# A change to a kernel

A Trainium2 kernel in Tile. Each change is traced through the code before it is run; then its result is given, and at the end why.

## The inputs

From the reference program:

~~~python
D_MODEL = 1024
BATCH = 1
SEQ = 512
DEPTH = 2
A_HEADS = 8
A_KV_GROUPS = 2
A_HEAD_DIM = 64
CMP_BLOCK = 32
CMP_STRIDE = 16
SLC_BLOCK = 64
SLC_TOPK = 16
N_LOCAL_BLOCKS = 2
WINDOW = 512
NSA_Q_BLOCK = 64
FORCE_SCORE = 1e9
B_HEADS = 8
Q_LORA = 256
KV_LORA = 128
NOPE_DIM = 64
ROPE_DIM = 32
V_DIM = 64
ROPE_THETA = 10000.0
Q_BLOCK = 128
C_HEADS = 8
C_HEAD_DIM = 64
C_WIDTH = C_HEADS * C_HEAD_DIM
DECAY_LORA = 64
AAA_LORA = 64
GATE_LORA = 128
GN_EPS = 64e-5
N_BUCKETS = 32
MAX_DISTANCE = 128
D_FF = 2816
CONV_WIDTH = 3
EPS = 1e-6
A_Q = A_HEADS * A_HEAD_DIM
A_KV = A_KV_GROUPS * A_HEAD_DIM
A_GATE = 3 * A_HEADS
A_COLS = A_Q + 6 * A_KV + A_GATE
B_COLS = Q_LORA + KV_LORA + ROPE_DIM
C_COLS = 3 * C_WIDTH + DECAY_LORA + AAA_LORA + GATE_LORA
MERGE_COLS = 3 * D_MODEL
IN_COLS = A_COLS + B_COLS + C_COLS + MERGE_COLS
A_OUT = A_HEADS * A_HEAD_DIM
B_OUT = B_HEADS * V_DIM
C_OUT = C_WIDTH
MIX_WIDTH = A_OUT + B_OUT + C_OUT
~~~

The reference program's inputs, by name, type and shape:

~~~text
x: float32 [1, 512, 1024]
c: float32 [1, 1024]
rel_bias: float32 [32, 8]
ada_w: float32 [2, 1024, 6144]
ada_b: float32 [2, 6144]
norm_gain: float32 [2, 4, 1024]
w_in: float32 [2, 1024, 6584]
nsa_cmp_pos: float32 [2, 2, 32, 64]
nsa_cmp_w1: float32 [2, 2, 2048, 64]
nsa_cmp_w2: float32 [2, 2, 64, 64]
mla_q_norm: float32 [2, 256]
mla_kv_norm: float32 [2, 128]
mla_w_uq: float32 [2, 256, 768]
mla_w_ukv: float32 [2, 128, 1024]
rwkv_mu: float32 [2, 1792]
rwkv_w0: float32 [2, 512]
rwkv_a0: float32 [2, 512]
rwkv_k_k: float32 [2, 512]
rwkv_k_a: float32 [2, 512]
rwkv_w2: float32 [2, 64, 512]
rwkv_a2: float32 [2, 64, 512]
rwkv_g2: float32 [2, 128, 512]
rwkv_r_k: float32 [2, 8, 64]
rwkv_ln: float32 [2, 2, 512]
w_branch: float32 [2, 1536, 1024]
w_out: float32 [2, 1024, 1024]
ffn_up: float32 [2, 1024, 5632]
ffn_conv_w: float32 [2, 3, 5632]
ffn_conv_b: float32 [2, 5632]
ffn_down: float32 [2, 2816, 1024]
~~~

## The kernel

This version passes the check below. Parts that the changes do not touch are left out, as marked.

~~~python
import math
import numpy as np
import concourse.bass as bass
from concourse import mybir
import concourse._compat as _compat
FT = mybir.dt.float32
FR = mybir.dt.float32r
AF = mybir.ActivationFunctionType
OP = mybir.AluOpType
AX = mybir.AxisListType
L = 2
S = 512
D = 1024
# ... lines 14 to 36 left out
KP_IND = 256
# ... lines 38 to 46 left out
KP_N = KP_MC + 4 * 32
class Ev:
    def __init__(self):
        self.deps = None
class Op:
    __slots__ = ("engs", "nbytes", "cols")
    def __init__(self, engs, nbytes=0, cols=0.0):
        self.engs = engs
        self.nbytes = nbytes
        self.cols = cols
# ... lines 57 to 94 left out
    def find(self, n, cls, ready, job=None):
# ... lines 96 to 166 left out
class Task:
# ... lines 168 to 170 left out
    def ready(self):
# ... lines 172 to 177 left out
class Sched:
# ... lines 179 to 187 left out
        self.cur = None
# ... lines 189 to 191 left out
    def spawn(self, gen, prio=5, name=""):
        k = Task()
        k.gen, k.prio, k.name = gen, prio, name
        k.deps = [(self.now, None)]
        k.base = None
        k.done = Ev()
        if name == "gemm":
            self.fill = k
        k.seq = self.nseq
        self.nseq += 1
        self.tasks.append(k)
        if self.cur is not None:
            k.deps = list(self.cur.deps)
        self._step(k, None)
        return k.done
    def set(self, ev):
        ev.deps = list(self.cur.deps)
    def free_at(self):
        return max([t if g is None else t + FREE for t, g in self.cur.deps])
    def fork(self):
        k = self.cur
        if k.base is None:
            k.base = (list(k.deps), [])
        k.base[1].extend(k.deps)
        k.deps = list(k.base[0])
    def join(self):
        k = self.cur
        k.deps = _merge(k.deps + k.base[1])
        k.base = None
    def _step(self, k, val):
        prev, self.cur = self.cur, k
# ... lines 223 to 228 left out
        self.cur = prev
# ... lines 230 to 257 left out
    def run(self):
        while self.tasks:
# ... lines 260 to 303 left out
            _, k, e, c, st = best
# ... lines 305 to 339 left out
    return ap.tensor.name.startswith("ps")
def _ptr(*a):
    return 61.0 * sum(x is not None and not isinstance(x, float) for x in a)
class Kern:
    def __init__(self, nc, tc, A, dump=None):
        self.nc, self.tc, self.A = nc, tc, A
        self.sch = Sched()
        self.dump = dump or {}
    def pe(self, mms):
        cost = cols = 0.0
        for out, lhsT, rhs, st, sp in mms:
            n, m = _fsz(rhs), _fsz(lhsT)
            if lhsT.dtype == FR:
                cost += max(n / 2.4, m / 1.2) + 3
                cols += n * lhsT.shape[0] * min(m, 128) / 16384
            else:
                c = max(n / 0.6, m / 0.684)
                if m <= 64:
                    c = (n / 0.6 + 47) / 2 if n > 16 else 53
                cost += c
                cols += 4 * n * lhsT.shape[0] * min(m, 128) / 16384
        yield Op([("PE", cost)], cols=cols)
        for out, lhsT, rhs, st, sp in mms:
            self.nc.tensor.matmul(out, lhsT, rhs, start=st, stop=sp)
# ... lines 364 to 368 left out
    def act(self, out, in_, func, bias=0.0, scale=1.0, accum=None):
        ps = _psum(in_)
        np_ = (accum is not None) + (not isinstance(bias, float)) + (not isinstance(scale, float))
        yield Op([("ACT", 0.833 * _fsz(in_) + (52 if ps else 94) + 93 * np_)])
        kw = {}
        if accum is not None:
            kw["accum_out"] = accum
        self.nc.scalar.activation(out, in_, func, bias=bias, scale=scale, **kw)
# ... lines 377 to 379 left out
    def stt(self, out, a, s, b, op0, op1):
        yield Op([("DVE", 1.045 * _fsz(out) + 66 + _ptr(s))])
        self.nc.vector.scalar_tensor_tensor(out, a, s, b, op0, op1)
    def ts(self, out, a, s1, s2, op0, op1=None, psum=False):
        yield Op([("DVE", (1.045 if psum else 0.525) * _fsz(out) + 66 + _ptr(s1, s2))])
        if op1 is None:
            self.nc.vector.tensor_scalar(out, a, s1, None, op0)
        else:
            self.nc.vector.tensor_scalar(out, a, s1, s2, op0, op1)
# ... lines 389 to 391 left out
    def cp(self, out, in_, scale=None, only=None, psum=True):
# ... lines 393 to 418 left out
    def fork(self):
        self.sch.fork()
    def join(self):
        self.sch.join()
# ... lines 423 to 425 left out
    def dma(self, out, in_):
        nb = _fsz(out) * out.shape[0] * 4
        yield Op([("SP", 460.0)], nbytes=nb)
# ... lines 429 to 432 left out
    def pages(self, n=1, cls=None, job=None):
        i = yield Alloc(self.mem, n, cls, job)
        return i
# ... lines 436 to 439 left out
    def pfree(self, i, n=1):
        self.mem.give(i, n, self.sch.free_at())
    def pg(self, i, n=1):
        if i >= self.NF + self.NX:
            i -= self.NF + self.NX
            return self.ytile[:, i * 512:(i + n) * 512]
        if i >= self.NF:
            i -= self.NF
            return self.xtile[:, i * 512:(i + n) * 512]
        return self.arena[:, i * 512:(i + n) * 512]
# ... lines 450 to 452 left out
    def rfree(self, i, n=1):
        self.memr.give(i, n, self.sch.free_at())
# ... lines 455 to 462 left out
    def open_xy(self, w, dt):
        self.nx += 1
        pool = self.tc.tile_pool(name=f"{w}{self.nx}", bufs=1, side="left" if w == "x" else "right")
# ... lines 466 to 484 left out
    def bank(self, cls="c"):
        i = yield Alloc(self.banks, 1, cls)
        return i
    def bfree(self, i):
        self.banks.give(i, 1, self.sch.free_at())
# ... lines 490 to 492 left out
    def smfree(self, i, n=1):
        self.small.give(i, n, self.sch.free_at())
    def smt(self, i, n=1):
        return self.smallt[:, i * 16:(i + n) * 16]
    def kc(self, off, n):
        return self.kpack[:, off:off + n]
    def set(self, ev):
        self.sch.set(ev)
    def spawn(self, gen, prio=5, name=""):
        return self.sch.spawn(gen, prio, name)
    def stream_load(self, chunks):
        for ch in chunks:
# ... lines 505 to 516 left out
        for ch in chunks:
# ... lines 518 to 531 left out
    def stream_lo(self, chunks):
        for ch in chunks:
# ... lines 534 to 537 left out
            else:
                self.raws.give(ch["raw"], 1, self.sch.free_at())
            self.set(ch["ready"])
    def chunk(self, src, n):
        ch = {"src": src, "n": n, "loaded": Ev(), "hid": Ev(), "ready": Ev()}
        self.chunks.append(ch)
        return ch
    def chunk_done(self, ch):
        if ch.get("xhl"):
            self.rfree(ch["hl"], 4)
        else:
            self.hls.give(ch["hl"], 1, self.sch.free_at())
    def ch_unit(self, chunk, base, nk, rhs_hi, rhs_lo, evac, prio=4, name=""):
# ... lines 551 to 558 left out
        return self.spawn(evac(b), prio, name)
    def first_units(self, units, h, evac):
        bs = []
        for half in range(2):
            for t in range(2 * half, 2 * half + 2):
                yield h["ev"][t]
            sl = slice(half * 256, half * 256 + 256)
            for u, (kind, idx, ch) in enumerate(units):
                if half == 0:
                    yield ch["ready"]
                    bs.append((yield from self.bank("g")))
                out = self.ps[bs[u]][:, sl]
                for k in range(8):
                    hi, lo = ch["hi"][:, k * 128:(k + 1) * 128], ch["lo"][:, k * 128:(k + 1) * 128]
                    rh, rl = h["hi"][:, k, sl], h["lo"][:, k, sl]
# ... lines 574 to 578 left out
    def start_units(self, units, h, evac):
        bs = {}
        for k in range(8):
            yield h["evk"][k]
            for u, (kind, idx, ch) in enumerate(units):
                if k < self.JOIN[u]:
                    continue
                if u not in bs:
                    yield ch["ready"]
# ... lines 588 to 594 left out
                if k == 7:
                    self.chunk_done(ch)
                    evac(idx, bs[u])
        self.sch.cool = True
    def tk_mms(self, out, lh, ll, wh, wl, first, last):
        return [(out, lh, wh, first, False), (out, lh, wl, False, False), (out, ll, wh, False, last)]
    MLA_PAR = 1
    NSA_PAR = 2
    RW_PAR = 2
    NSA_AFTER = True
    RW_JOB = 17
    BOOT = ("c x0 i x1 a0 p x2 a1 x3 a2 a3 w0 w1 a4 w2 a5 a6 a7 a8 w3 a9 a10 a11 w4 "
# ... lines 607 to 614 stand in the diff
    NF, NR, NX, NY, NRAW, NHL = 13, 30, 30, 8, 3, 3
    ZG_CAP = 9
    BANK_CAPS = {"c": 5, "g": 3, "k": 4, "p": 4, "f": 5, "p0": 2}
    ORDER = ("C12 C13 C0 C4 C8 C1 C5 C9 T1 T0 C2 C6 C10 Q0 K0 C3 C7 C11 Q1 K1 A6 A7 A4 A5 A0 A1 A2 A3 !go_mod2 "
             + " ".join(f"Z1{2 * i} Z1{2 * i + 1} B1{i}" for i in range(4)) + " "
             + " ".join(f"Z2{2 * i} Z2{2 * i + 1} B2{i}" for i in range(4)) + " !go_gt1 "
             + " ".join(f"Z0{2 * i} Z0{2 * i + 1} B0{i}" for i in range(4))).split()
    def run(self, out_ap):
        nc, tc = self.nc, self.tc
        self.out_ap = out_ap
        NRAW, NHL = self.NRAW, self.NHL
        NSM = 32
        with tc.tile_pool(name="sb", bufs=1) as sb, \
                tc.tile_pool(name="ps", bufs=1, space=bass.MemoryType.PSUM) as pp, \
# ... lines 629 to 637 left out
            self.cond = sb.tile([128, 8], FT, name="cond")
            self.ones = sb.tile([128, 128], FT, name="ones")
# ... lines 640 to 657 left out
            with tc.manual_schedule():
# ... lines 659 to 661 left out
                self.sch.run()
                self.ypool.__exit__(None, None, None)
                self.xpool.__exit__(None, None, None)
    def main(self):
# ... lines 666 to 668 left out
        for ch in self.chunks[self.NHL:self.N0]:
            ch["extra"] = ch["xhl"] = True
        self.init_ev = Ev()
        self.st0 = {}
        self.spawn(self.consts(), 2, "const")
        self.nv = [Ev() for _ in range(4)]
# ... lines 675 to 683 left out
    def ev(self, *key):
        if key not in self.EV:
            self.EV[key] = Ev()
        return self.EV[key]
    def init(self):
        s = yield from self.sm(1)
        yield from self.dma(self.cond, self.A["ccol"])
        t = self.smt(s)[:, 0:8]
        yield from self.act(t, self.cond, AF.Tanh, scale=0.5)
        yield from self.ts(t, t, 0.5, 0.5, OP.mult, OP.add)
        yield from self.tt(self.cond, self.cond, t, OP.mult)
        self.smfree(s)
        self.set(self.init_ev)
    def consts(self):
        yield from self.mset(self.ones, 1.0)
# ... lines 699 to 705 left out
    def boot(self):
        A, ev = self.A, self.ev
        self.boot_ada = []
        self.x0 = [None] * 4
        for tok in self.BOOT.split():
# ... lines 711 to 713 left out
            elif k == "a":
                assert i == len(self.boot_ada)
                self.boot_ada.append(self.ada_load(A["wada"][0, i // 4, i % 4], 0))
            elif k == "x":
                self.spawn(self.norm_first(i), 0, f"norm{i}")
            elif k == "i":
                self.spawn(self.load_to(self.kpack[:, 0:128], A["kpack"][:, 0:128], ev("ident")), 0, "const")
            elif k == "k":
                self.spawn(self.load_to(self.kpack[:, 128:], A["kpack"][:, 128:], ev("const")), 0, "const")
            elif k == "p":
                self.spawn(self.load_to(self.cpk[0], A["cpack"][0], ev("cols", 0)), 0, "const")
            elif k == "w":
                self.spawn(self.load_chunk(self.chunks[i]), 0, "load")
            elif k == "r":
# ... lines 728 to 732 left out
    def ada_load(self, src, prio=1):
        res = {}
        def go():
            res["r"] = yield from self.pages(2, None if prio else "ada")
            yield from self.dma(self.pg(res["r"], 2), src)
        return res, self.spawn(go(), prio, "adald")
    def ada(self):
        for blk in range(4):
            self.spawn(self.ada_block(0, blk, self.boot_ada[4 * blk:4 * blk + 4]), 1, "ada")
        for l in range(L):
            for blk in range(0 if l else 4, 12):
                if blk == 0:
                    yield self.ev("go_next", l - 1)
                elif blk == 4:
                    yield self.ev("go_mod2", l)
                elif blk == 8:
                    yield self.ev("go_gt1", l)
                elif blk == 10:
                    yield self.ev("go_gt2", l)
                yield from self.ada_block(l, blk)
# ... lines 753 to 796 stand in the diff
        if blk >= 8:
            which, half = divmod(blk - 8, 2)
            key = ("gt1", "gt2")[which]
            if half == 0:
                self.EV[(key + "p", l)] = yield from self.pages(2)
            gp = self.pg(self.EV[(key + "p", l)], 2)[:, half * 512:(half + 1) * 512]
            t = yield from self.pages(2)
# ... lines 804 to 810 stand in the diff
            self.pfree(t, 2)
            if half == 1:
                self.set(self.ev(key, l))
        else:
# ... lines 815 to 823 stand in the diff
            cb = CP_ADAB + 24 * which
            yield self.ev("cols", l)
            yield Op([("DVE", 72.0)])
            self.nc.vector.tensor_tensor(dst, two(o[:, 0:4]),
                                         two(self.cpk[l][:, cb:cb + 16])[:, :, 2 * s:2 * s + 2], OP.add)
            if onpe:
                yield Op([("DVE", 72.0)])
                self.nc.vector.tensor_tensor(dst, two(o[:, 4:8]), dst, OP.add)
            self.bfree(b)
            go = (CP_G2 if which else CP_G0) + 2 * s
# ... lines 834 to 840 stand in the diff
        p = yield from self.pages(3)
        oh = self.pg(p, 3)
        yield from self.dma(oh[0:32, 0:512], A["onehot"])
        yield from self.dma(oh[0:32, 512:520], A["rel_bias"])
        b = yield from self.bank()
        yield from self.pe([(self.ps[b][0:8, :], oh[0:32, 512:520], oh[0:32, 0:512], True, True)])
        rt = oh[0:8, 640:1280]
        yield from self.act(rt[:, 0:512], self.ps[b][0:8, :], AF.Copy, scale=-1.0)
        self.bfree(b)
        yield from self.mset(rt[:, 512:640], BIG)
        yield from self.dma(self.rtd, rt)
        r = self.rtd[0:1, 0:1]
        yield from self.dma(self.sbt, bass.AP(tensor=r.tensor, offset=r.offset, ap=[[0, 128], [1, 8 * 640]]))
# ... lines 854 to 856 left out
        for i in range(4):
# ... lines 858 to 861 left out
            for qt in range(4):
                j0 = 415 - 128 * qt
                n = min(31, (511 - j0) // 16 + 1)
                yield Op([("DVE", 2 * n * 1.045 + 66)])
                self.nc.vector.tensor_copy(Bc[:, qt, i:i + 5:4, 0:n], zv[:, :, j0:j0 + 16 * (n - 1) + 1:16])
# ... lines 867 to 871 left out
    def hT(self, l, which):
        key = ("hT", l, which)
        if key not in self.EV:
            self.EV[key] = {"ev": [Ev() for _ in range(4)], "evk": [Ev() for _ in range(8)], "alloc": None, "lock": False}
        return self.EV[key]
    def hT_alloc(self, l, which):
        h = self.hT(l, which)
        if h["alloc"] is None:
            if not h["lock"]:
                h["lock"] = True
                h["aev"] = Ev()
# ... lines 883 to 890 left out
    def norm_first(self, t):
# ... lines 892 to 896 left out
        st = self.smt(s)
        j = yield from self.pages(2, "junk")
        yield from self.act(self.pg(j, 2), xp, AF.Square, accum=st[:, 0:1])
        self.pfree(j, 2)
        yield from self.ts(st[:, 2:3], st[:, 0:1], D * 1e-6, None, OP.add)
        yield from self.rms(st[:, 4:5], st[:, 2:3], 1.0 / D, 0.0)
        for i in range(2):
            sl = slice(i * 512, (i + 1) * 512)
            self.fork()
            e = yield Op([("ACT", 613.0), ("DVE", 396.0)])
            if e == "ACT":
                self.nc.scalar.activation(xp[:, sl], xp[:, sl], AF.Copy, scale=st[:, 4:5])
            else:
                self.nc.vector.tensor_scalar(xp[:, sl], xp[:, sl], st[:, 4:5], None, OP.mult)
        self.join()
        self.smfree(s)
        self.set(self.nv[t])
    def pre_first(self):
        h = yield from self.hT_alloc(0, 0)
        sh, sc = self.adac[0][:, 0:8], self.adac[0][:, 8:16]
        def block(k):
# ... lines 918 to 928 left out
            self.fork()
            yield from self.act(hi, o, AF.Identity, bias=sh[:, k:k + 1], scale=sc[:, k:k + 1])
            self.fork()
            e = yield Op([("ACT", 664.0), ("DVE", 722.0)])
            if e == "ACT":
                self.nc.scalar.activation(fp, o, AF.Identity, bias=sh[:, k:k + 1], scale=sc[:, k:k + 1])
            else:
                self.nc.vector.tensor_scalar(fp, o, sc[:, k:k + 1], sh[:, k:k + 1], OP.mult, OP.add)
            self.join()
# ... lines 938 to 941 left out
        yield from self.par([block(k) for k in range(8)], 0, "preh")
        for t in range(4):
            self.pfree(self.x0[t], 2)
    def pre(self, l, which, t, x, evs=None):
        xp = self.pg(x, 2)
        s = yield from self.sm(1)
        st = self.smt(s)
        j = yield from self.pages(2)
        jp = self.pg(j, 2)
        for i in range(2):
            if evs is not None:
                yield evs[i]
            sl = slice(i * 512, (i + 1) * 512)
            yield from self.act(jp[:, sl], xp[:, sl], AF.Square, accum=st[:, i:i + 1])
        yield from self.ts(st[:, 2:3], st[:, 0:1], st[:, 1:2], D * 1e-6, OP.add, OP.add)
        yield from self.rms(st[:, 4:5], st[:, 2:3], 1.0 / D, 0.0)
        ev = []
        for i in range(2):
            sl = slice(i * 512, (i + 1) * 512)
            self.fork()
            yield from self.ts(jp[:, sl], xp[:, sl], st[:, 4:5], None, OP.mult)
            ev.append(Ev())
            self.set(ev[i])
        self.join()
        self.pfree(x, 2)
        self.smfree(s)
        sc = self.adac[l][:, (1 + 2 * which) * 8:(2 + 2 * which) * 8]
# ... lines 969 to 972 left out
        def half(i):
# ... lines 974 to 980 left out
            for k in range(4):
                kk = i * 4 + k
                self.fork()
                e = yield Op([("ACT", 344.0), ("DVE", 320.0)])
                src, dst = o[:, k * 128:(k + 1) * 128], fp[:, kk, :]
                if e == "ACT":
                    self.nc.scalar.activation(dst, src, AF.Identity, bias=sh[:, kk:kk + 1], scale=sc[:, kk:kk + 1])
                else:
                    self.nc.vector.tensor_scalar(dst, src, sc[:, kk:kk + 1], sh[:, kk:kk + 1], OP.mult, OP.add)
            self.join()
            self.bfree(b)
            ks = slice(i * 4, i * 4 + 4)
# ... lines 993 to 998 left out
        yield from self.dmp(f"h{l}_{which}_{t}", fp)
        self.pfree(f, 2)
        self.set(h["ev"][t])
    def post(self, l, which, t, done, banks):
        key = "gt1" if which == 0 else "gt2"
        s = yield from self.sm(1)
        st = self.smt(s)
# ... lines 1006 to 1023 left out
        yield from self.act(self.pg(q), self.ps[bB], AF.Square, accum=st[:, 1:2])
# ... lines 1025 to 1031 left out
        for i in (0, 1):
            sl = slice(i * 512, (i + 1) * 512)
# ... lines 1034 to 1041 left out
        cnt = self.EV.setdefault(("postcnt", l, which), [0])
# ... lines 1043 to 1054 left out
    def plan(self, l):
        A = self.A
        P = {"units": []}
# ... lines 1058 to 1101 left out
    def layer(self, l, units, nh):
        ev = self.ev
        st = {}
        self.st = st
# ... lines 1106 to 1123 left out
        left = []
        for kind, idx, ch in units:
# ... lines 1126 to 1131 left out
        for kind, idx, ch in units:
# ... lines 1133 to 1235 left out
        bank = {}
# ... lines 1237 to 1279 left out
        yield from self.cp(hi, self.ps[b], only="ACT")
# ... lines 1281 to 1313 left out
        yield from self.act(self.pg(p), self.ps[b], AF.Tanh, scale=0.5)
# ... lines 1315 to 1349 left out
        yield from self.act(pp, o, AF.Identity, bias=cw[:, CP_CB + f:CP_CB + f + 1], scale=w[2])
# ... lines 1351 to 1440 left out
        yield from self.cp(hi, f, only="ACT")
# ... lines 1442 to 1449 left out
    def evac_MQ(self, l, st, hf, i, b):
# ... lines 1451 to 1466 left out
        if i == 3:
            yield self.ev("qrp", l, hf, 2)
            a = self.pg(st["qr", 2])
            for j in range(4):
                sl = slice(32 * j, 32 * j + 32)
# ... lines 1472 to 1498 left out
    def soft_head(self, qk, mask_ap, scale, gate_ap, base, w):
# ... lines 1500 to 1514 left out
        prio = self.sch.cur.prio
        name = self.sch.cur.name
        yield from self.par([rows(qt) for qt in (3, 2, 1, 0)], prio, name)
        r = sm[:, 8:12]
        yield Op([("DVE", 100.0)])
        nc.vector.reciprocal(r, sm[:, 4:8])
        if gate_ap is not None:
            yield from self.tt(r, r, gate_ap, OP.mult)
        for qt in range(4):
            self.fork()
            dst = self.p_row(base, w, qt)
            yield from self.ts(dst, dst, sm[:, 8 + qt:9 + qt], None, OP.mult)
        self.join()
        def cols(grp):
# ... lines 1529 to 1532 left out
            for kt in grp:
                for qt in range(kt, 4):
                    trs.append((o[:, c:c + 128], self.p_blk(base, w, qt, kt), self.ident()))
# ... lines 1536 to 1538 left out
            for kt in grp:
                n = (4 - kt) * 128
                self.fork()
                yield from self.cp(self.p_col(base, w, kt), B3(o[:, c:c + n]))
                c += n
            self.join()
            self.bfree(b)
        yield from self.par([cols(g) for g in ((0,), (1,), (2, 3))], prio, name)
        self.smfree(s)
    def pv_list(self, bank_out, v_ap, base, w, first):
        return [(bank_out[:, kt * 128:512].rearrange("p (q c) -> p q c", c=128), v_ap(kt), self.p_col(base, w, kt),
                 first and kt == 0, False) for kt in range(4)]
    def mla(self, l, st):
# ... lines 1552 to 1555 left out
        for hf in range(2):
# ... lines 1557 to 1562 left out
            for i in range(2):
# ... lines 1564 to 1567 left out
                dn.append(self.spawn(self.mla_pair(l, st, hf, i), 2, f"mla{hf}{i}"))
# ... lines 1569 to 1572 left out
    def mla_head(self, l, st, hf, j, base, w):
        Q, K = self.pg(st["mQ", hf, j // 2] + j % 2), self.pg(st["mK", hf, j // 2] + j % 2)
        mk = self.pg(st["mmask"])
        yield from self.soft_head(
            lambda qt, n: [(Q[0:96, qt * 128:(qt + 1) * 128], K[0:96, 0:n])],
            lambda qt: mk[:, 384 - 128 * qt:512], 96.0 ** -0.5, None, base, w)
# ... lines 1579 to 1600 left out
    def compress(self, l, st):
# ... lines 1602 to 1609 left out
        b2 = yield from self.bank()
        o, o2 = self.ps[b], self.ps[b2]
        mms, mm2 = [], []
        for u in range(16):
            for j in range(2):
                U = self.pg(st["u", j], 2).rearrange("p (g t) -> p g t", g=2)
                lt = wp[:, j * 1024 + u * 64:j * 1024 + (u + 1) * 64]
                mms.append((o[64 * j:64 * j + 64, 0:62].rearrange("p (g n) -> p g n", g=2), lt,
                            U[:, :, 2 * u:2 * u + 16 * 30 + 1:16], u == 0, u == 15))
                mm2.append((o2[64 * j:64 * j + 64, 0:1], lt,
# ... lines 1620 to 1627 left out
        self.bfree(b2)
# ... lines 1629 to 1632 left out
        yield from self.ts(x, o[:, 0:62], sm[:, 0:1], None, OP.add, psum=True)
        self.bfree(b)
        yield from self.tt(t, x, x, OP.mult)
        yield from self.ts(t, t, 0.044715, 1.0, OP.mult, OP.add)
        yield from self.tt(t, t, x, OP.mult)
        yield from self.act(t, t, AF.Tanh, scale=math.sqrt(2.0 / math.pi))
        yield from self.ts(t, t, 0.5, 0.5, OP.mult, OP.add)
# ... lines 1640 to 1646 left out
        kc = yield from self.pages(1)
        kp = self.pg(kc)
        st["kc"] = kc
        yield from self.cp(kp[:, 0:31], o[:, 0:31])
# ... lines 1651 to 1653 left out
        mm = []
        for g in range(2):
            for j in range(4):
                mm.append((o[32 * j:32 * j + 31, g * 64:(g + 1) * 64], x[64:128, g * 31:(g + 1) * 31], w2[64:128, :], True, True))
        yield from self.pe(mm)
        for j in range(4):
            yield from self.cp(kp[32 * j:32 * j + 31, 64:192], o[32 * j:32 * j + 31, 0:128])
# ... lines 1661 to 1664 left out
        self.set(self.ev("kc", l))
# ... lines 1666 to 1673 left out
    def nsa(self, l, st):
# ... lines 1675 to 1683 left out
        bc = yield from self.pages(2, None, job)
        Bc = self.pg(bc, 2).rearrange("p (q h n) -> p q h n", q=4, h=8)
        yield from self.dma(self.pg(bc, 2), self.sbc)
        for i in range(4):
            yield self.ev("q", l, i)
        kp = self.pg(st["kc"])
        yield from self.mset(self.pg(pc, 2), 0.0)
        s = yield from self.sm(4)
        sm = self.smt(s, 4)
        mn = sm[:, 0:32]
        sums = sm[:, 32:64]
        for g in range(2):
# ... lines 1696 to 1704 stand in the diff
        self.pfree(bc, 2)
        P3 = self.pg(pc, 2).rearrange("p (a n) -> p a n", n=32)
        yield from self.red(mn, P3[:, :, 0:31], OP.min)
        yield from self.tt(P3[:, :, 0:31], P3[:, :, 0:31], mn[:, :, None].to_broadcast([128, 32, 31]), OP.subtract)
        yield from self.act(P3[:, :, 0:31], P3[:, :, 0:31], AF.Exp, scale=-1.0)
        mc = self.kc(KP_MC, 128).rearrange("p (q n) -> p q n", q=4)
        for qt in range(4):
            yield from self.tt(Pc[:, qt, :, 0:31], Pc[:, qt, :, 0:31],
                               mc[:, qt, None, 0:31].to_broadcast([128, 8, 31]), OP.mult)
        yield from self.red(sums, P3[:, :, 0:31], OP.add)
        yield from self.ts(sums, sums, 1e-30, None, OP.max)
        yield Op([("DVE", 280.0)])
        nc.vector.reciprocal(sums, sums)
        gt = self.smt(st["gates"], 6).rearrange("p (q h b) -> p q h b", q=4, h=8)
        yield from self.tt(sums.rearrange("p (q h) -> p q h", q=4), sums.rearrange("p (q h) -> p q h", q=4),
                           gt[:, :, :, 0], OP.mult)
        yield from self.tt(P3[:, :, 0:31], P3[:, :, 0:31], sums[:, :, None].to_broadcast([128, 32, 31]), OP.mult)
        self.smfree(s, 4)
        ct = yield from self.pages(2, None, job)
        for g in range(2):
            b = yield from self.bank()
            o = self.ps[b]
            yield from self.tr([(o[:, qt * 128:(qt + 1) * 128], Pc[:, qt, 4 * g:4 * g + 4, :], self.ident()) for qt in range(4)])
# ... lines 1728 to 1734 left out
        for i in range(4):
            if i >= self.NSA_PAR:
                yield dn[i - self.NSA_PAR]
            dn.append(self.spawn(self.nsa_pair(l, st, i), 3, f"nsap{i}"))
# ... lines 1739 to 1742 left out
        self.pfree(st["kc"])
# ... lines 1744 to 1751 left out
    def nsa_keys(self, l, st, dy):
# ... lines 1753 to 1756 left out
        for br in range(2):
            k = self.pg(st["k", br])
            lo = self.rpg(st["nk"] + 3 * br + 2)
            for g in range(2):
                sl, ot = slice(64 * g, 64 * g + 64), slice(64 - 64 * g, 128 - 64 * g)
                hh = self.rpg(st["nk"] + 3 * br + g)
                self.fork()
                yield from self.cp(hh[sl], k[sl], psum=False)
                yield from self.tt(lo[sl], k[sl], hh[sl], OP.subtract)
                self.fork()
                yield from self.cp(hh[ot], k[sl], psum=False)
            self.join()
            self.pfree(st["k", br])
    def nsa_query(self, l, st, i):
        q = self.pg(st["q", i])
        st["nq", i] = yield from self.rpages(2, "nq")
        for g in range(2):
            sl, ot = slice(64 * g, 64 * g + 64), slice(64 - 64 * g, 128 - 64 * g)
            hl = self.rpg(st["nq", i] + g)
            self.fork()
            yield from self.cp(hl[sl], q[sl], psum=False)
            yield from self.tt(hl[ot], q[sl], hl[sl], OP.subtract)
        self.join()
        self.pfree(st["q", i])
    def nsa_head(self, l, st, i, g, br, base):
# ... lines 1782 to 1784 left out
        sl = slice(64 * g, 64 * g + 64)
        gt = self.smt(st["gates"], 6).rearrange("p (q h b) -> p q h b", q=4, h=8)
        yield from self.soft_head(
            lambda qt, n: [(q[:, qt * 128:(qt + 1) * 128], hh[:, 0:n]), (q[sl, qt * 128:(qt + 1) * 128], lo[sl, 0:n])],
            lambda qt: st["S", i][:, g, 384 - 128 * qt:512], 1.0, gt[:, :, hd, br], base, g)
    def nsa_pair(self, l, st, i):
        b = None
        vp = self.pg(st["v"], 2).rearrange("p (w t c) -> p w t c", w=2, t=4)
        kp = self.pg(st["kc"])
# ... lines 1794 to 1797 left out
        for br in (1, 2):
# ... lines 1799 to 1804 left out
            if br == 1:
                b = yield from self.bank()
                o = self.ps[b]
                yield from self.pe([(o[64 * g:64 * g + 64, :], kp[32 * i:32 * i + 31, 64 + g * 64:64 + (g + 1) * 64],
# ... lines 1809 to 1820 left out
    def rwkv_setup(self, l, st):
        A = self.A
# ... lines 1823 to 1831 left out
        for i in range(4):
            if i >= self.RW_PAR:
                yield dn[i - self.RW_PAR]
            dn.append(self.spawn(self.rwkv_pair(l, st, i), 1, f"rw{i}"))
# ... lines 1836 to 1841 left out
    def evac_C(self, l, st, i, b):
# ... lines 1843 to 1846 left out
        yield from self.ts(om, mu, -1.0, 1.0, OP.mult, OP.add)
        p = yield from self.pages(1)
        pp = self.pg(p)
        yield from self.act(pp, o, AF.Copy, scale=om)
        yield from self.stt(pp[:, 1:512], o[:, 0:511], mu, pp[:, 1:512], OP.mult, OP.add)
# ... lines 1852 to 1855 left out
        elif i == 13:
            yield from self.act(pp, pp, AF.Tanh, scale=0.5)
            yield from self.ts(pp, pp, 0.5, 0.5, OP.mult, OP.add)
        st["c", i] = p
        self.set(self.ev("c", l, i))
    def rwkv_pair(self, l, st, i):
        nc, A = self.nc, self.A
        tts = range(4)
        idn = self.ident()
        name = self.sch.cur.name
# ... lines 1866 to 1874 left out
        rp = self.pg(rb, 2)
        src = A["rwrow"][l, i]
        yield from self.dma(rp[:, 0:896], bass.AP(tensor=src.tensor, offset=src.offset, ap=[[0, 128], [1, 896]]))
        w0, a0, k_k, k_a, r_k, ln0, ln1 = [rp[:, j * 128:(j + 1) * 128] for j in range(7)]
# ... lines 1879 to 1885 left out
        AR = yield from self.pages(2, None, job)
        al, X1p = self.pg(AR), self.pg(AR + 1)
        P = {}
        def decay():
            P["th"] = yield from self.pages(1, None, job)
            thp = self.pg(P["th"])
            b = yield from self.bank()
            yield from self.pe([(self.ps[b][:, t * 128:(t + 1) * 128], wd[0:64, t * 128:(t + 1) * 128],
                                 w2p[0:64, i * 128:(i + 1) * 128], True, True) for t in tts])
            yield from self.tt(T4(thp), T4(self.ps[b]), bc4(w0), OP.add)
            self.bfree(b)
            yield from self.act(thp, thp, AF.Tanh, scale=0.5)
# ... lines 1898 to 1905 stand in the diff
            self.fork()
            yield from self.tt(al, self.ps[b], thp, OP.subtract)
            yield from self.act(al, al, AF.Exp, scale=-C1, bias=eb[:, 1:2])
            self.fork()
            yield from self.act(self.pg(P["di"]), self.ps[b], AF.Exp, scale=C1, bias=eb[:, 2:3])
            self.fork()
            yield from self.act(self.pg(P["rho"]), self.ps[b], AF.Exp, scale=-C1, bias=eb[:, 0:1])
            self.fork()
            yield from self.act(DC, self.ps[b2][:, 0:8], AF.Exp, scale=-C1, bias=eb[:, 3:4])
            self.join()
            self.bfree(b2)
            self.bfree(b)
            b = yield from self.bank()
            yield from self.pe([(self.ps[b][:, t * 128:(t + 1) * 128], wd[64:128, t * 128:(t + 1) * 128],
                                 w2p[64:128, i * 128:(i + 1) * 128], True, True) for t in tts])
            yield from self.tt(T4(thp), T4(self.ps[b]), bc4(a0), OP.add)
            self.bfree(b)
            yield from self.act(thp, thp, AF.Tanh, scale=0.5)
        tok = {}
        def token(nm, ci):
            b = yield from self.bank()
            yield from self.tr([(self.ps[b][:, t * 128:(t + 1) * 128], self.pg(st["c", ci])[:, t * 128:(t + 1) * 128], idn)
                                for t in tts])
# ... lines 1929 to 1933 left out
        def keys():
            yield from token("k", 4 + i)
            kp = self.pg(tok["k"])
            P["kk"] = yield from self.pages(1, None, job)
            P["j"] = yield from self.pages(1, None, job)
            kk, jp = self.pg(P["kk"]), self.pg(P["j"])
            yield from self.tt(T4(kk), T4(kp), bc4(k_k), OP.mult)
            yield from self.act(jp, kk, AF.Square)
            yield from self.red(ss, T8(jp))
            yield from self.ts(ss, ss, 1e-24, None, OP.max)
            yield from self.powr(rn, ss, self.mhalf)
            yield from self.tt(T8(kk), T8(kk), rn[:, :, None].to_broadcast([128, 8, 64]), OP.mult)
            yield from self.ts(k_a, k_a, 0.5, None, OP.mult)
        yield from self.par([decay(), keys(), token("r", i), token("v", 8 + i)], self.sch.cur.prio, name)
        kp, rr, vv = self.pg(tok["k"]), self.pg(tok["r"]), self.pg(tok["v"])
        kk, jp = self.pg(P["kk"]), self.pg(P["j"])
        thp, rho, di = self.pg(P["th"]), self.pg(P["rho"]), self.pg(P["di"])
        bt, ka = thp, kp
# ... lines 1952 to 1955 left out
        def chan(q, srcp):
            b = yield from self.bank()
            yield from self.tr([(self.ps[b][:, t * 128:(t + 1) * 128], srcp[:, t * 128:(t + 1) * 128], idn) for t in tts])
# ... lines 1959 to 1961 left out
        pr = self.sch.cur.prio
        yield from self.stt(jp, thp, 1.0, kk, OP.add, OP.mult)
        yield from self.tt(jp, jp, di, OP.mult)
        yield from self.stt(T4(thp), T4(thp), -1.0, bc4(k_a), OP.add, OP.mult)
        yield from self.stt(kp, thp, 1.0, kp, OP.add, OP.mult)
        self.fork()
        yield from self.cp(thp, jp, only="DVE", psum=False)
        dn[2] = self.spawn(chan(2, bt), pr, name)
        self.fork()
        yield from self.tt(al, al, kk, OP.mult)
        dn[0] = self.spawn(chan(0, al), pr, name)
        self.fork()
        yield from self.tt(jp, rr, kp, OP.mult)
        yield from self.tt(T4(jp), T4(jp), bc4(r_k), OP.mult)
        yield from self.red(bon, T8(jp))
        self.fork()
        yield from self.tt(rho, rho, rr, OP.mult)
        dn[1] = self.spawn(chan(1, rho), pr, name)
        self.fork()
        yield from self.tt(kp, kp, di, OP.mult)
        dn[3] = self.spawn(chan(3, ka), pr, name)
        self.join()
        self.pfree(P["di"])
        self.pfree(tok["r"])
        self.pfree(P["kk"])
        self.pfree(P["j"])
# ... lines 1988 to 1993 left out
        hct = [(h, t, c) for t in tts for h in range(2) for c in range(2)]
        cs = lambda c: slice(64 * c, 64 * c + 64)
# ... lines 1996 to 1999 left out
        def chunk_mat(q, M, mo, h):
# ... lines 2001 to 2003 left out
            hs = slice(64 * h, 64 * h + 64)
            mm = []
            for t in tts:
                for c in range(2):
                    tk = slice(t * 128 + 64 * c, t * 128 + 64 * c + 64)
                    mm.append((o[64 * c:64 * c + 64, t], T[hs, tk], arT[hs, :, tk], True, True))
            yield from self.pe(mm[0:4])
            yield from self.pe(mm[4:8])
            yield from self.tt(M[:, h], o, self.kc(mo, 128).rearrange("p (w c) -> p w c", w=2)[:, None]
# ... lines 2013 to 2016 left out
        self.pfree(P["rho"])
        def left():
# ... lines 2019 to 2023 left out
            mm = [(o[cs(c), t, h], Ak[cs(c), h, t, 0], v4[cs(c), t, h], True, True) for h, t, c in hct]
            yield from self.pe(mm[:8])
            yield from self.pe(mm[8:])
# ... lines 2027 to 2029 left out
        yield from self.par([chunk_mat(2, Ab, KP_MB, h) for h in range(2)], pr, name)
        self.pfree(CT2)
        dl = self.spawn(left(), pr, name)
        XT = yield from self.rw_inverse(Ab, i, job)
# ... lines 2034 to 2038 left out
        def solve(h):
            b = yield from self.bank()
            o = self.ps[b].rearrange("p (t w c) -> p t w c", t=4, w=2)
            yield from self.pe([(o[cs(c), t], XTp[cs(c), h, t], alx[cs(c), :, t, h, :], True, True)
                                for t in tts for c in range(2)])
            yield from self.cp(G[:, h], o, scale=-0.5)
            self.bfree(b)
        yield from self.par([solve(h) for h in range(2)], pr, name)
# ... lines 2047 to 2058 left out
        def mat_rm(c):
            b = yield from self.bank()
            o = self.ps[b].rearrange("p (w t j) -> p w t j", w=2, t=4)
            mm = []
            for t in tts:
                for h in range(2):
                    mm.append((o[cs(h), 0, t], G[cs(c), h, t, 0], Ab[cs(c), h, t, 1], True, True))
            for t in tts:
                for h in range(2):
                    mm.append((o[cs(h), 1, t], G[cs(c), h, t, 0], bt4[cs(c), t, h], True, True))
            yield from self.pe(mm[:8])
            yield from self.pe(mm[8:])
            self.fork()
            yield from self.tt(Mp[:, :, c], o[:, 1], self.kc(KP_I2, 64)[:, None, :].to_broadcast([128, 4, 64]), OP.add)
            self.fork()
            yield from self.tt(Rp[:, :, c], o[:, 0], rT[:, :, c], OP.add)
            self.join()
            self.bfree(b)
        def mat_k(c):
            b = yield from self.bank()
            o = self.ps[b][:, 0:256].rearrange("p (t j) -> p t j", t=4)
            mm = []
            for t in tts:
                for h in range(2):
                    mm.append((o[cs(h), t], ka4[cs(c), t, h], v4[cs(c), t, h], True, False))
# ... lines 2084 to 2088 left out
        def local():
            b = yield from self.bank()
            o = self.ps[b].rearrange("p (t h c) -> p t h c", t=4, h=2)
            mm = []
# ... lines 2093 to 2126 left out
        yield from self.par([carried(h) for h in range(2)], pr, name)
# ... lines 2128 to 2163 left out
    def rw_inverse(self, Ab, i, job):
        nc = self.nc
        cs = lambda c: slice(64 * c, 64 * c + 64)
        tts = range(4)
        hct = [(h, t, c) for h in range(2) for t in tts for c in range(2)]
        A_ = Ab[:, :, :, 0]
# ... lines 2170 to 2199 left out
        XT = V(self.pg(xt))
# ... lines 2201 to 2206 left out
        X = V(self.pg(x))
# ... lines 2208 to 2213 left out
        mm = [(o[cs(c), h, t], A_[cs(c), h, t], X[cs(c), h, t], True, True) for h, t, c in hct]
# ... lines 2215 to 2220 left out
        mm = [(o[cs(c), h, t], Pm[cs(c), h, t], XT[cs(c), h, t], True, True) for h, t, c in hct]
# ... lines 2222 to 2231 left out
        mm = [(o[dn(c), h, t, 0:32], A_[up(c), h, t, 32:64], X[up(c), h, t, 0:32], True, True) for h, t, c in hct]
# ... lines 2233 to 2240 left out
        mm = [(o[up(c), h, t, 32:64], Pm[dn(c), h, t, 0:32], XT[dn(c), h, t, 32:64], True, True) for h, t, c in hct]
# ... lines 2242 to 2256 left out
def _constants():
    f = np.float32
    K = {}
    kp = np.zeros((128, KP_N), f)
# ... lines 2261 to 2296 left out
    mm = np.zeros((128, 512), f)
# ... lines 2298 to 2374 left out
    A = {n: nc.dram_tensor(f"in_{n}_dram", a.shape, FT, kind="ExternalInput").ap() for n, a in arrays.items()}
# ... lines 2376 to 2388 left out
~~~

## The check

Each version is built for the chip and then run in the instruction-level simulator with its race detector on. The run must end, and the outputs must be finite and agree with the reference within bounds. A version can fail by a data race, a semaphore race, a deadlock, NaN or inf, wrong values, a read of memory that it has not written, or a refusal by the build. The simulator fills memory that was never written with NaN and refuses most reads of bytes that still belong to an earlier tile. Tile gives a tile its slot at its first write; tiles of one tag take their slots in the order in which the code first writes them, while other ready work may be reordered; a deadlock over slots is found when the kernel is built.

## Change 1, to the kernel above

~~~diff
--- before.py
+++ after.py
@@ -607,8 +607,7 @@
             "a12 a13 a14 a15 k r")
     N0 = 5
     WO_KEEP, DN_KEEP = 2, 2
-    ADA_PE = ((0,), (0,), (), ())
-    ADA_ACC = 1
+    ADA_ENG = ("PPDGDDGD", "PPDGDDDD", "DGDDDDDD", "DDDDDDDD", "GGGGGGGG")
     ADA_CAP = 20
     JOIN = (0, 0, 0, 2, 2)
     NFIRST = 3
@@ -753,44 +752,59 @@
     def ada_block(self, l, blk, loads=None):
         A = self.A
         early = loads is not None
-        onpe = self.ADA_PE[blk] if early else ()
-        na = self.ADA_ACC if early else 1
-        acc = yield from self.pages(na)
-        ap = [self.pg(acc + i) for i in range(na)]
+        pat = self.ADA_ENG[blk if early else 4]
+        onpe = "P" in pat
+        ch = [c for c in "DG" if c in pat]
+        acc = yield from self.pages(len(ch))
+        ap = [self.pg(acc + i) for i in range(len(ch))]
+        chain = {c: [] for c in ch}
         if not early:
             loads = [self.ada_load(A["wada"][l, blk, 0])]
         b = None
-        cnt = [0] * na
+        def add(c):
+            a = ap[ch.index(c)]
+            first = True
+            for k in range(8):
+                if pat[k] != c:
+                    continue
+                yield ready[k // 2]
+                w = self.pg(loads[k // 2][0]["r"], 2)[:, (k % 2) * 512:(k % 2 + 1) * 512]
+                sc = self.cond[:, k:k + 1]
+                if first and c == "D":
+                    yield from self.ts(a, w, sc, None, OP.mult)
+                elif first:
+                    yield from self.act(a, w, AF.Copy, scale=sc)
+                elif c == "D":
+                    yield from self.stt(a, w, sc, a, OP.mult, OP.add)
+                else:
+                    yield from self.act(w, w, AF.Copy, scale=sc)
+                    yield Op([("POOL", 1225.0)])
+                    self.nc.gpsimd.tensor_tensor(a, w, a, OP.add)
+                first = False
+                left[k // 2] -= 1
+                if left[k // 2] == 0:
+                    self.pfree(loads[k // 2][0]["r"], 2)
+        ready = [Ev() for _ in range(4)]
+        left = [2] * 4
+        prio, name = self.sch.cur.prio, self.sch.cur.name
+        sums = [self.spawn(add(c), prio, name) for c in ch]
         for q in range(4):
             if not early and q < 3:
                 loads.append(self.ada_load(A["wada"][l, blk, q + 1]))
             yield loads[q][1]
             if early and q == 0:
                 yield self.init_ev
-            r = loads[q][0]["r"]
-            rp = self.pg(r, 2)
-            if q in onpe:
-                first = b is None
-                if first:
-                    b = yield from self.bank()
-                assert first
-                yield from self.pe([(self.ps[b][:, 4 + j:5 + j], rp[:, i * 512 + j * 128:i * 512 + (j + 1) * 128],
+            self.set(ready[q])
+            if pat[2 * q] == "P":
+                rp = self.pg(loads[q][0]["r"], 2)
+                b = yield from self.bank()
+                yield from self.pe([(self.ps[b][64 * u:64 * u + 64, 4 + j:5 + j],
+                                     rp[:, i * 512 + j * 128 + 64 * u:i * 512 + j * 128 + 64 * u + 64],
                                      self.cond[:, 2 * q + i:2 * q + i + 1], i == 0, i == 1)
-                                    for j in range(4) for i in range(2)])
-                self.pfree(r, 2)
-                continue
-            for j in range(2):
-                self.fork()
-                k = 2 * q + j
-                w = rp[:, j * 512:(j + 1) * 512]
-                z = sum(cnt) % na
-                if cnt[z] == 0:
-                    yield from self.ts(ap[z], w, self.cond[:, k:k + 1], None, OP.mult)
-                else:
-                    yield from self.stt(ap[z], w, self.cond[:, k:k + 1], ap[z], OP.mult, OP.add)
-                cnt[z] += 1
-            self.join()
-            self.pfree(r, 2)
+                                    for j in range(4) for i in range(2) for u in range(2)])
+                self.pfree(loads[q][0]["r"], 2)
+        for d in sums:
+            yield d
         if b is None:
             b = yield from self.bank()
         o = self.ps[b]
@@ -804,7 +818,7 @@
             tp = self.pg(t, 2)
             src = A["adarow"][l, which, half]
             yield from self.dma(tp, bass.AP(tensor=src.tensor, offset=src.offset, ap=[[0, 128], [1, 1024]]))
-            yield from self.pe([(o, self.ones, ap[0], True, True)])
+            yield from self.pe([(o, self.ones, a, i == 0, i == len(ap) - 1) for i, a in enumerate(ap)])
             yield from self.tt(gp, o, tp[:, 0:512], OP.add)
             self.bfree(b)
             yield from self.tt(gp, gp, tp[:, 512:1024], OP.mult)
@@ -815,9 +829,10 @@
             which, s = divmod(blk, 4)
             mm = []
             for j in range(4):
-                sl = slice(j * 128, (j + 1) * 128)
-                g = [(a[:, sl], self.ones[:, 0:1]) for a in ap]
-                mm += [(o[:, j:j + 1], a, c, i == 0, i == len(g) - 1) for i, (a, c) in enumerate(g)]
+                for i, a in enumerate(ap):
+                    for u in range(2):
+                        mm.append((o[64 * u:64 * u + 64, j:j + 1], a[:, j * 128 + 64 * u:j * 128 + 64 * u + 64],
+                                   self.ones[:, 0:1], i == 0, i == len(ap) - 1))
             yield from self.pe(mm)
             two = lambda p: p.rearrange("p (a c) -> p a c", a=2)
             dst = two(self.adac[l][:, 16 * which:16 * which + 16])[:, :, 2 * s:2 * s + 2]
@@ -834,7 +849,7 @@
             sc = self.adac[l][:, 16 * which + 8 + 2 * s:16 * which + 10 + 2 * s]
             yield from self.stt(sc, sc, 1.0, self.cpk[l][:, go:go + 2], OP.add, OP.mult)
             self.set(self.ev("mod", l, which, s))
-        self.pfree(acc, na)
+        self.pfree(acc, len(ch))
     def bias_table(self):
         A = self.A
         yield self.ev("start", 0)
@@ -1696,9 +1711,9 @@
             b = yield from self.bank()
             o = self.ps[b].rearrange("p (q h n) -> p q h n", q=4, h=4)
             for qt in range(4):
-                yield from self.pe([(o[:, qt, i, 0:31],
-                                     self.pg(st["q", i])[64 * g:64 * g + 64, qt * 128:(qt + 1) * 128],
-                                     kp[64 * g:64 * g + 64, 0:31], True, True) for i in range(4)])
+                yield from self.pe([(o[64 * u:64 * u + 64, qt, i, 0:31],
+                                     self.pg(st["q", i])[64 * g:64 * g + 64, qt * 128 + 64 * u:qt * 128 + 64 * u + 64],
+                                     kp[64 * g:64 * g + 64, 0:31], True, True) for i in range(4) for u in range(2)])
             hs = slice(4 * g, 4 * g + 4)
             yield from self.tt(Pc[:, :, hs, 0:31], o[:, :, :, 0:31], Bc[:, :, hs, 0:31], OP.add)
             self.bfree(b)
@@ -1898,8 +1913,9 @@
             b = yield from self.bank()
             b2 = yield from self.bank()
             yield from self.pe([(self.ps[b], self.kc(KP_TRI, 128), thp, True, True)]
-                               + [(self.ps[b2][:, 2 * t:2 * t + 2], thp[:, t * 128:(t + 1) * 128], self.kc(KP_IND, 2),
-                                   True, True) for t in tts])
+                               + [(self.ps[b2][64 * u:64 * u + 64, 2 * t:2 * t + 2],
+                                   thp[:, t * 128 + 64 * u:t * 128 + 64 * u + 64], self.kc(KP_IND, 2),
+                                   True, True) for t in tts for u in range(2)])
             eb = self.kc(KP_EB, 4)
             P["di"] = yield from self.pages(1, None, job)
             P["rho"] = yield from self.pages(1, None, job)
~~~

### Trace

1. The diff, in order.
 - Constants: `ADA_PE` and `ADA_ACC` give way to `ADA_ENG`, one letter per 128-row slab k=0..7. Four strings serve the early blocks; the fifth, "GGGGGGGG", serves every later block.
 - `ada_block` main part: accumulator pages become one per letter among D and G. Spawned `add(c)` chains use DVE, or ACT plus `nc.gpsimd`. The events `ready`, the counters `left` and page frees move. The P matmuls are split into two 64-partition outputs.
 - blk >= 8: the ones matmul accumulates over `ap`.
 - blk < 8: the column sums are split by u into PSUM partitions 0-63 and 64-127.
 - `pfree(acc, len(ch))`.
 - `nsa`: score matmuls split by u.
 - `decay`: `KP_IND` matmuls split by u.

2. Are all names bound before a chain runs? `spawn` calls `self._step(k, None)` at once, so `add` starts before `spawn` returns. `ready` and `left` are assigned above the line `sums = [self.spawn(add(c), prio, name) for c in ch]`; `ap`, `ch`, `pat` and `loads` are earlier still. For later blocks `loads` holds one entry at that time, but `add` touches `loads[k // 2]` only after `yield ready[k // 2]`, and `self.set(ready[q])` follows `loads.append` and `yield loads[q][1]`. The leftover `chain` dict is unused. Of the removed constants, no printed line still reads either.

3. Slab coverage for block 0, "PPDGDDGD": q=0 is PP, taken by PE with `cond` columns 0 and 1. D takes k=2,4,5,7; G takes k=3,6. All eight slabs are used once. Frees: `left` is [2,2,2,2]; q=1 drops once by D and once by G; q=2 twice by D; q=3 by G then D. Each reaches 0 once and frees there. `left[0]` is untouched because PE frees q=0 itself. Block 1, "PPDGDDDD": D takes 2,4,5,6,7 and G takes 3. Block 2, "DGDDDDDD": D takes 0,2..7 and G takes 1. Block 3: all D, one page. Later blocks: G takes 0..7, freeing after k=1,3,5,7. No slab is dropped or doubled.

4. Is each accumulator written before it is read? The first D trip is `ts(a, w, sc, None, OP.mult)`; the first G trip is `act(a, w, AF.Copy, scale=sc)`. Both fill [128,512] whole. Block 1's G chain has only this first trip, so its page holds w·cond, as wanted. Later trips read `a` after it exists, in one generator. The main task issues the ones matmuls only after `for d in sums: yield d`.

5. Does the in-place `act(w, w, AF.Copy, scale=sc)` spoil another reader? `w` is one 512-column half of the two-page load; the other half belongs to the other k. Slab k has one letter, so nobody else reads that half. Free comes after both halves' users have been emitted. Ordering between ACT's write, the GpSimd read and the next DMA into the page rests on the dependency tracking over tile accesses, which adds the semaphores.

6. Is `nc.gpsimd.tensor_tensor(a, w, a, OP.add)` legal? All three operands are fp32 pages in SBUF, so the PSUM ban is not touched. Consecutive adds read and write the same page `a`; as in step 5, the dependency tracking over tile accesses adds the semaphores between them. Port sharing with VectorE costs time only. `Op([("POOL", 1225.0)])` needs the scheduler to know "POOL"; its engine table is left out.

7. Is `cond` ready? Early blocks: `yield self.init_ev` at q=0 precedes `self.set(ready[0])`, and ready[1..3] are set later in the same task. `init` sets the event after the final `tt` on `self.cond`. Later blocks run in `ada()` without that wait, as previously, yet their reads come after `init` has long been emitted: early blocks must give the modulation before `go_mod2`, and data dependencies order the read.

8. Written bits in block 0's P matmuls, order j, i, u: (i=0,u=0,start), (i=0,u=1,start), (i=1,u=0), (i=1,u=1). Does the second start erase the first group's bits? The PSUM page of the Trainium skill gives the cleared zone as the bank times the 32-partition quadrants written. u=0 writes quadrants 0-1, u=1 quadrants 2-3, so i=1,u=0 finds its bit set and adds. j=1's starts come after both j=0 groups are finished, and starts clear bits rather than data. All of columns 4..7 are written on 128 partitions.

9. Column sums, ap of length 2: for j: (D,u0,start), (D,u1,start), (G,u0), (G,u1). Same argument; columns 0..3 end complete and columns 4..7 keep their data for `o[:, 4:8]`. Values: lhsT `a[:, j*128+64u : +64]` lands on partitions 64u.., which is the old mapping. With one chain both start and stop are true.

10. Legality of [64u:64u+64] outputs: K=128, M=64, output at 0 or 64, both allowed column-tile starts. `compress` already writes `o[64 * j:64 * j + 64, ...]` with 64-column lhsT.

11. blk >= 8: `ap` has one G page, so start and stop are true on one [128,512] fp32 bank. Unchanged sum.

12. `nsa`: query columns `qt*128+64u..+64` go to partitions 64u; K rows stay 64g for both operands. Within one bank all matmuls of a g share row tile 64g, so the row-tile collision does not arise; column tiles may share a bank. Each is single-shot, and all 128 partitions of columns 0:31 are covered before `tt` reads them.

13. `decay`: `thp[:, t*128+64u..]` to `[64u.., 2t:2t+2]`, t=0..3. Columns 0..7 are covered for `self.ps[b2][:, 0:8]`. Equivalent.

14. Can pages run out into a deadlock? Early accumulators take 2+2+2+1=7 pages instead of 4. Boot loads stay bounded by `ADA_CAP = 20`, x0 takes 8. That is 35 against 13+30+8=51 if x and y pages are open; the boot state is left out. Later blocks may now hold four loads (8 pages) because the q loop no longer waits for sums. Those loads hold no bank and wait for no foreign event: the G chain consumes and frees them, so no cycle forms on printed lines.

15. Bank holding: blocks 0 and 1 hold a bank while the sums finish, as they did through their q loop. Chains need no bank, so they cannot wait on it, except that `ready[0]` of blocks 0 and 1 precedes the bank request and ready[1] follows it.

16. Weighing: no certain fault appears. The riskiest new access is the in-place scaled slab feeding GpSimd, closed by the single letter per slab and by `left[k // 2] == 0` before `pfree`. Remaining doubt is the unseen "POOL" entry and the page budget at boot. A pass is the likeliest result.

Verdict before the run: it passes the check (chance of passing: 77 in 100).

### Result

The version passed the check.

## Why change 1 passed

A near version was refused by the build:

~~~text
ValueError: I-177: Engine Pool is invalid for TensorScalarPtr instruction. Must be DVE. A scalar_tensor_tensor runs only on the Vector engine (DVE), and the compiler refuses the program. Use nc.vector.scalar_tensor_tensor
  line 661, in run: self.sch.run()
  line 318, in run: self._step(k, e)
  line 224, in _step: k.req = k.gen.send(val)
  line 781, in add: self.nc.gpsimd.scalar_tensor_tensor(a, w, sc, a, OP.mult, OP.add)
~~~

From that version to this one (the hunks that bear on the fault; 5 others are left out):

~~~diff
--- before.py
+++ after.py
@@ -778,6 +778,7 @@
                     yield from self.stt(a, w, sc, a, OP.mult, OP.add)
                 else:
-                    yield Op([("POOL", 806.0)])
-                    self.nc.gpsimd.scalar_tensor_tensor(a, w, sc, a, OP.mult, OP.add)
+                    yield from self.act(w, w, AF.Copy, scale=sc)
+                    yield Op([("POOL", 1225.0)])
+                    self.nc.gpsimd.tensor_tensor(a, w, a, OP.add)
                 first = False
                 left[k // 2] -= 1
~~~

The easiest place to break was the new GpSimd chain in `add`. Its work is w·cond + a. The near version did this in one instruction, `self.nc.gpsimd.scalar_tensor_tensor(a, w, sc, a, OP.mult, OP.add)`, and was refused: "Engine Pool is invalid for TensorScalarPtr instruction. Must be DVE." That rule comes from the message.

Here the multiply moves to ScalarE, `yield from self.act(w, w, AF.Copy, scale=sc)`, and the add is `self.nc.gpsimd.tensor_tensor(a, w, a, OP.add)`. The second has no pointer scalar, and its operands are SBUF pages. The skill's GPSIMD page shows a `TENSOR_TENSOR` add there.

Scaling in place is sound because each slab k carries one letter, so no other chain reads that half. The page goes back only at `if left[k // 2] == 0`, and `for d in sums: yield d` holds the column sums until every chain of the block has issued.

The split matmuls hold by the PSUM page: a start clears the written bits of the bank, not its data, on the quadrants written, so the u=0 and u=1 groups clear different quadrants, and K order within each is kept.

On a chip. No chip run of this version is shown, and a pass in the simulator leaves that open.

The trace in hindsight. Step 6 decided it: the `nc.gpsimd.tensor_tensor` add on fp32 SBUF pages is legal; steps 3 and 5 closed slab coverage and page reuse, steps 8 and 9 the written bits. Two details are false. Step 1 says that the events `ready` and the counters `left` move; the diff adds both, and only the page frees move. Step 3: "q=3 by G then D" fixes an order the code does not: k=6 and k=7 of block 0 sit in separate spawned chains, and whichever brings `left[3]` from 1 to 0 frees. Recounts hold: 7 accumulator pages against 4, and 7+20+8=35 against 13+30+8=51. Steps 7 and 14 leaned on left-out lines (the source of `go_mod2`, the boot state), and step 6 left the "POOL" entry open. The pass settles the entry and the page budget for the simulator; the near version had already got past its own `Op([("POOL", 806.0)])`.

To carry over. When an accumulation moves to GpSimd, check the instruction form as well as its operands: `scalar_tensor_tensor` is refused there, while a scale on ScalarE followed by a GpSimd `tensor_tensor` add was accepted. If that scale is done in place, check that no other chain reads the slab.
